# A change to a kernel

A Trainium2 kernel in Tile for eight cores. Each change is traced through the code before it is run; then its result is given, and at the end why.

## The inputs

From the reference program:

~~~python
D_MODEL = 1024
BATCH = 1
SEQ = 1024
DEPTH = 2
HEAD_DIM = 64
N_MIX_HEADS = D_MODEL // HEAD_DIM
HEADS_A = (3 * N_MIX_HEADS) // 8
HEADS_B = (3 * N_MIX_HEADS) // 8
HEADS_C = N_MIX_HEADS - HEADS_A - HEADS_B
Q_LORA = D_MODEL // 4
KV_LORA = D_MODEL // 8
QK_NOPE = HEAD_DIM
QK_ROPE = HEAD_DIM // 2
V_DIM_A = HEAD_DIM
DILATED_PAIRS = ((128, 1), (512, 4), (2048, 16))
GRID_W = 64
NA_ROWS = 8
NA_COLS = 16
NA_QCOLS = 16
NA_KCOLS = 2 * NA_COLS
D_FF = 4 * D_MODEL
ROPE_THETA = 10000.0
Q_BLOCK = 128
NORM_EPS = 1e-6
NEG_INF = -1e30
COLS_A = Q_LORA + KV_LORA + QK_ROPE
COLS_B = 3 * HEADS_B * HEAD_DIM
COLS_C = 3 * HEADS_C * HEAD_DIM
IN_COLS = COLS_A + COLS_B + COLS_C
WIDTH_A = HEADS_A * V_DIM_A
WIDTH_B = HEADS_B * HEAD_DIM
WIDTH_C = HEADS_C * HEAD_DIM
MIX_WIDTH = WIDTH_A + WIDTH_B + WIDTH_C
kernel_name = "hybrid_mla_dilated_natten_encoder"
_drawn_inputs = setup_float32
def setup_float32(seed: int = 0) -> dict:
    key = jax.random.key(0)
    ks = jax.random.split(key, 16)
    def normal(k, shape, scale):
        return jax.random.normal(k, shape, dtype=jnp.float32) * scale
    def gain(k, shape):
        return 1.0 + 0.02 * jax.random.normal(k, shape, dtype=jnp.float32)
    return {
        "x": normal(ks[0], (BATCH, SEQ, D_MODEL), 1.0),
        "g_mix": gain(ks[1], (DEPTH, D_MODEL)),
        "w_in": normal(ks[2], (DEPTH, D_MODEL, IN_COLS), D_MODEL ** -0.5),
        "q_norm": gain(ks[3], (DEPTH, Q_LORA)),
        "w_uq": normal(ks[4], (DEPTH, Q_LORA, HEADS_A * (QK_NOPE + QK_ROPE)), Q_LORA ** -0.5),
        "kv_norm": gain(ks[5], (DEPTH, KV_LORA)),
        "w_ukv": normal(ks[6], (DEPTH, KV_LORA, HEADS_A * (QK_NOPE + V_DIM_A)), KV_LORA ** -0.5),
        "rpb": normal(ks[7], (DEPTH, HEADS_C, 2 * NA_ROWS - 1, 2 * NA_COLS - 1), 0.1),
        "out_norm_a": gain(ks[8], (DEPTH, WIDTH_A)),
        "out_norm_b": gain(ks[9], (DEPTH, WIDTH_B)),
        "out_norm_c": gain(ks[10], (DEPTH, WIDTH_C)),
        "w_out": normal(ks[11], (DEPTH, MIX_WIDTH, D_MODEL), MIX_WIDTH ** -0.5),
        "g_mlp": gain(ks[12], (DEPTH, D_MODEL)),
        "w_mlp_in": normal(ks[13], (DEPTH, D_MODEL, D_FF), D_MODEL ** -0.5),
        "w_mlp_out": normal(ks[14], (DEPTH, D_FF, D_MODEL), D_FF ** -0.5),
        "g_final": gain(ks[15], (D_MODEL,)),
    }
def setup_float32(seed=0):
    import zlib
    import numpy as np
    out = dict(_drawn_inputs(seed))
    spreads = {}
    factors = {'q_norm': 6.867,
     'kv_norm': 3.184,
     'out_norm_a': 5.173,
     'out_norm_b': 5.138,
     'out_norm_c': 5.828,
     'g_mlp': 3.05,
     'g_final': 2.871}
    for name, (base, spread) in spreads.items():
        noise = np.random.default_rng([zlib.crc32(name.encode()), seed]).standard_normal(out[name].shape)
        drawn = base * np.exp(spread * noise) if base else spread * noise
        out[name] = jnp.asarray(drawn.astype(out[name].dtype))
    for name, factor in factors.items():
        out[name] = (out[name] * factor).astype(out[name].dtype)
    return out
def setup_inputs():
    return {k: jnp.asarray(v).astype(jnp.bfloat16) for k, v in setup_float32(0).items()}
~~~

## The kernel

This version passes the check below. Parts that the changes do not touch are left out, as marked.

~~~python
import numpy as np
import ml_dtypes
import concourse.bass as bass
from concourse import mybir
F32 = mybir.dt.float32
F16 = mybir.dt.float16
BF = mybir.dt.bfloat16
AF = mybir.ActivationFunctionType
OP = mybir.AluOpType
AX = mybir.AxisListType
NEG = -1e30
HS = 32.0
# ... lines 13 to 20 left out
def _tables():
# ... lines 22 to 32 left out
    mc = np.where(ok, 0.0, NEG).reshape(1024, 640)
# ... lines 34 to 38 left out
    rope = np.concatenate(cols, 1).astype(np.float32)
    zz = np.zeros((64, 127))
# ... lines 41 to 45 left out
def kernel(tc, ins, outs):
# ... lines 47 to 59 left out
    win_g = first_block(nc.gpsimd.partition_id())
    slot_v = nc.s_assert_within(9 + 2 * first_block(pid_v) - 2 * pid_v, 1, 9)
    with tc.sbuf_pool(name="const", bufs=1) as cp, tc.sbuf_pool(name="wts", bufs=1) as wp, \
            tc.sbuf_pool(name="work", bufs=1) as sp, tc.sbuf_pool(name="work2", bufs=2) as sp2, \
            tc.psum_pool(name="pbig", bufs=3) as pb, tc.psum_pool(name="psm", bufs=1) as ps, tc.psum_pool(name="pacc", bufs=1) as pacc:
        def big(dt=F32, shape=(128, 1024), name="big"):
            return pb.tile(list(shape), dt, name=name, tag="big")
        def sm(dt=F32, shape=(128, 512), name="sm"):
            return ps.tile(list(shape), dt, name=name, tag="sm")
        def acc():
            return pacc.tile([128, 512], F32, name="acc", tag="acc")
        x_bf = sp2.tile([128, 1024], BF, name="x_bf", tag="hn")
        nc.sync.dma_start(out=x_bf[:], in_=ins["x"][0])
        ident_b = cp.tile([128, 128], BF, name="ident_b")
# ... lines 74 to 82 left out
        W = {}
        def load_wi(l, nms, gate=None):
            wi = ins["w_in"][l]
            src = {"A": (0, 416), "Bk": (800, 384), "Bv": (1184, 384), "Bq": (416, 384),
                   "Cqk": (1568, 512), "Cv": (2080, 256)}
            for nm in nms:
# ... lines 89 to 94 left out
                else:
                    c0, n = src[nm]
# ... lines 97 to 104 left out
        def load_rest(l, gate):
            W["o"] = wp.tile([128, 8, 1024], BF, name="w_o")
            W["m1"] = wp.tile([128, 8, 512], BF, name="w_m1")
            W["m2"] = wp.tile([128, 4, 1024], BF, name="w_m2")
# ... lines 109 to 120 left out
        zz = cp.tile([64, 127], BF, name="zz")
        nc.sync.dma_start(out=zz[:], in_=zz_d[:, :])
        maskc = cp.tile([128, 10, 64], BF, name="maskc")
# ... lines 124 to 139 left out
        def rstd_of(ss, scale=None, eps=1e-6):
            r = sp2.tile([128, 1], F32, name="rs_r", bufs=3)
            t = sp2.tile([128, 1], F32, name="rs_t", bufs=3)
            if scale is None:
                nc.vector.tensor_scalar(t[:], ss, 1e-6, None, op0=OP.add)
            else:
                nc.vector.tensor_scalar(t[:], ss, scale, eps, op0=OP.mult, op1=OP.add)
            nc.gpsimd.tensor_tensor(r[:], t[:], mhalf[:], op=OP.pow)
            return r
        def rstd_mix(ss, scale):
            return rstd_of(ss, scale / HS ** 2, 1e-6 / HS ** 2)
        junk = sp.tile([128, 1024], BF, name="junk")
        def meansq(ap, n, acc_out, part=None):
            w = n if part is None else part
            nc.scalar.activation(junk[:, 0:w], ap, AF.Square, scale=float(n ** -0.5), accum_out=acc_out)
        ss0 = sp2.tile([128, 1], F32, name="ss")
        meansq(x_bf[:], 1024, ss0[:])
        r_mix = rstd_mix(ss0[:], 1.0)
        gain_ps = sm(BF, (128, 62))
        nc.tensor.transpose(gain_ps[:], gain_bf[:], ident_b[0:62, 0:62])
# ... lines 160 to 162 left out
        nc.vector.tensor_scalar(gmix[:], gain_ps[:, 0:16], 1 / HS, None, op0=OP.mult)
        def gcol(nm, l):
            r0, n = gains[nm]
            return gain[:, r0 + l * n:r0 + (l + 1) * n]
        x_sb = sp.tile([128, 1024], F32, name="x_sb")
        nc.gpsimd.tensor_scalar(x_sb[:], x_bf[:], 1 / HS, None, op0=OP.mult)
        locA = sp.tile([128, 1158], F16, name="locA")
        nc.gpsimd.memset(locA[:], 1.0)
        locBk = sp.tile([128, 384], F16, name="locBk")
        locBv = sp.tile([128, 384], F16, name="locBv")
        locC = sp.tile([128, 512], F16, name="locC")
        mc = cp.tile([128, 4, 10, 64], BF, name="mc")
        rpt = cp.tile([64, 4, 10], BF, name="rpt")
        rpf = cp.tile([64, 4, 20], BF, name="rpf")
        nc.vector.memset(rpf[:], 0.0)
        def warm(n, src):
            t = acc()
            for _ in range(n):
                nc.tensor.matmul(t[:], ident_b[:], src, start=True, stop=True)
        def bias_head(l):
            tr = sm(BF, (31, 60))
            nc.tensor.transpose(tr[:], rpb_sb[:, l, :], ident_b[0:60, 0:60])
            trv = tr[:].rearrange("u (h r) -> u h r", h=4)
# ... lines 186 to 191 stand in the diff
            for j in range(8):
                c = c0 + j
                for a in range(2):
                    nc.tensor.matmul(pt[64 * a:64 * a + 64, j, :, :], zz[32 * a:32 * a + 31, 63 - c:127 - c], rpt[32 * a:32 * a + 31], start=(j == 0), stop=True, skip_group_check=True)
            nc.vector.tensor_tensor(mc[:, :, :, c0:c0 + 8], pt.rearrange("p c h j -> p h j c"), maskc[:, :, c0:c0 + 8].unsqueeze(1).broadcast_to([128, 4, 10, 8]), op=OP.add)
        def rope(dst, src, nh, half, tab, eng, r=None):
            cs = rope_t[:, tab:tab + half]
            sn = rope_t[:, tab + half:tab + 2 * half]
            sm_ = rope_t[:, tab + 2 * half:tab + 3 * half]
            t1 = sp2.tile([128, nh, 2, half], F16, name="rope1", tag="rope1_%d" % (nh * half), bufs=1)
            t2 = sp2.tile([128, nh, 2, half], F16, name="rope2", tag="rope2_%d" % (nh * half), bufs=1)
            def mul(o, i, a):
                a = a.unsqueeze(1).broadcast_to([128, nh, half])
                if r is None:
                    nc.vector.tensor_tensor(o, i, a, op=OP.mult)
                else:
                    nc.vector.scalar_tensor_tensor(o, i, r, a, op0=OP.mult, op1=OP.mult)
            mul(t1[:, :, 0, :], src[:, :, 0, :], cs)
            mul(t2[:, :, 0, :], src[:, :, 1, :], sm_)
            mul(t1[:, :, 1, :], src[:, :, 1, :], cs)
            mul(t2[:, :, 1, :], src[:, :, 0, :], sn)
            eng.tensor_tensor(dst, t1[:], t2[:], op=OP.add)
        TA_Q, TA_K, TB_Q, TB_K = 0, 48, 96, 192
        warm(6, ident_b[:].unsqueeze(1).broadcast_to([128, 4, 128]))
        for l in range(2):
            if l == 0:
                hT = sp.tile([128, 8, 128], F16, name="hT", tag="hT")
                for t in range(2):
                    tp = sm(BF, (128, 4, 128)) if t else big(BF, (128, 4, 128))
                    for j in range(4):
                        nc.tensor.transpose(tp[:, j, :], x_bf[:, 512 * t + 128 * j:512 * t + 128 * j + 128], ident_b[:])
                    nc.vector.tensor_tensor(hT[:, 4 * t:4 * t + 4, :], tp[:], gmix[:, 4 * t:4 * t + 4].unsqueeze(2).broadcast_to([128, 4, 128]), op=OP.mult)
            def proj(dst, w):
                for c in range(8):
                    nc.tensor.matmul(dst, hT[:, c, :], w[:, c, :], start=(c == 0), stop=(c == 7))
            qTA = sp.tile([128, 6, 128], F16, name="qTA")
            qTB = sp.tile([128, 3, 128], F16, name="qTB")
            qTC = sp.tile([128, 2, 128], F16, name="qTC")
            gatA = sp.tile([128, 8, 1158], F16, name="gatA", tag="gA")
            gatBk = sp.tile([128, 8, 384], F16, name="gatBk", tag="gBk")
            gatBv = sp.tile([128, 8, 384], F16, name="gatBv", tag="gBv")
            gatC = sp.tile([128, 8, 512], F16, name="gatC", tag="gC")
            gatC24 = gatC[:].rearrange("p b (s f) -> p (b s) f", s=2)
            locCv = locC[:].rearrange("p (s f) -> p s f", s=2)
            def hv(ap, nh, half):
                return ap.rearrange("p (h t f) -> p h t f", h=nh, t=2)
            with tc.collective(replica_groups=GROUPS, shared_outs=[gatA[:], gatBk[:], gatBv[:], gatC[:]], sems=4) as cc:
                def gather(i, gat, loc):
                    cc.remote_dma_broadcast_einops(gat, loc[:], remote_sem=cc.sems[i], repeat="R p f -> S p R f")
                    cc.wait_inc(cc.sems[i], 16, acquire=[gat])
                def transposes(dst, src, n, w=128):
# ... lines 243 to 347 stand in the diff
                    if cs[0] == 0:
                        pC["k"] = acc()
                    for c in cs:
                        nc.tensor.matmul(pC["k"][:], hT[:, c, :], W["Cqk"][:, c, :], start=(c == 0), stop=(c == 7))
                def keys_C2():
                    nc.scalar.activation(krC[:], pC["k"][:], AF.Copy, scale=r_mix[:])
                def keys_C3():
                    pv = acc()
                    proj(pv[:, 0:256], W["Cv"])
                    nc.scalar.activation(locCv[:, :, 128:256], pv[:, 0:256].rearrange("p (s f) -> p s f", s=2), AF.Copy, scale=r_mix[:])
                def keys_C4():
                    tk = sm(F16, (128, 4, 128))
                    transposes(tk, krC, 4)
# ... lines 361 to 369 stand in the diff
                    nc.vector.tensor_scalar(rqs[:], pA["rq"][:], float(96 ** -0.5), None, op0=OP.mult)
                    wv = W["uq"][:].rearrange("p c (h d) -> p c h d", d=96)
                    qn = acc()
                    for c in range(2):
                        nc.tensor.matmul(qn[:, 0:384], caT[:, c, :], wv[:, c, :, 0:64], start=(c == 0), stop=(c == 1))
                    qp = sm()
                    for c in range(2):
                        nc.tensor.matmul(qp[:, 0:192], caT[:, c, :], wv[:, c, :, 64:96], start=(c == 0), stop=(c == 1))
                    nc.scalar.activation(qrow[:, :, 0:64], qn[:, 0:384].rearrange("p (h d) -> p h d", d=64), AF.Copy, scale=rqs[:])
                    rope(qrow[:, :, 64:96].rearrange("p h (t f) -> p h t f", t=2), hv(qp[:, 0:192], 6, 16), 6, 16, TA_Q, nc.vector, pA["rq"][:])
                def queries_A2():
                    tpq = sm(F16, (128, 6, 128))
                    transposes(tpq, qrow[:].rearrange("p h d -> p (h d)"), 6, 96)
                    nc.vector.tensor_copy(qTA[0:96, :, :], tpq[0:96, :, :])
                kw = {}
                st_C = {}
                o_all = sp.tile([128, 1024], F32, name="o_all")
                mixT = sp.tile([128, 8, 128], F16, name="mixT")
                oacc = {}
                rsum = {}
                def div(nm, c0, h0, n, den):
                    d = 65 if nm == "A" else 64
                    o = oacc[nm]
                    rc = sp2.tile([128, n], F32, name="rc", tag="rc", bufs=2)
                    nc.vector.reciprocal(rc[:], den)
                    nc.vector.tensor_tensor(o_all[:, c0:c0 + 64 * n].rearrange("p (h d) -> p h d", d=64), o[:, 0:d * n].rearrange("p (h d) -> p h d", d=d)[:, :, 0:64], rc[:].unsqueeze(2).broadcast_to([128, n, 64]), op=OP.mult)
                def norm_stages(nm, c0, n):
                    st = {}
                    def f1():
                        ss = sp2.tile([128, 1], F32, name="ss")
                        meansq(o_all[:, 128 * c0:128 * (c0 + n)], 128 * n, ss[:])
                        st["r"] = rstd_of(ss[:])
                    def f2():
                        st["on"] = sp2.tile([128, 128 * n], F16, name="on", tag="on")
                        nc.vector.tensor_scalar(st["on"][:], o_all[:, 128 * c0:128 * (c0 + n)], st["r"][:], None, op0=OP.mult)
                    def f3():
                        tp = sm(F16, (128, n, 128))
                        transposes(tp, st["on"], n)
                        nc.vector.tensor_tensor(mixT[:, c0:c0 + n, :], tp[:], gcol(nm, l).unsqueeze(2).broadcast_to([128, n, 128]), op=OP.mult)
                    return [f1, f2, f3]
                def unit_A(h):
                    st = {}
                    def f0():
                        S = big()
# ... lines 414 to 421 left out
                    def f1b():
                        T = big()
# ... lines 424 to 435 left out
                def unit_BC(nm, i):
                    st = {}
                    B = nm == "B"
                    nk, nb, nh = (1024, 8, 6) if B else (640, 5, 4)
                    qT = qTB if B else qTC
                    def f0(mid=lambda: None):
                        S = [big(), big()]
                        w = nk // 2
                        for t in range(2):
                            for a in range(2):
                                lo = 64 * a
                                rhs = gatBk[lo:lo + 64, 4 * t:4 * t + 4, 128 * i:128 * i + 128] if B else kw[0][lo:lo + 64, 5 * t:5 * t + 5, 64 * i:64 * i + 64]
                                nc.tensor.matmul(S[a][:, 512 * t:512 * t + w], qT[lo:lo + 64, i, :], rhs, start=True, stop=True)
                        st["s"] = []
                        for a in range(2):
                            sx = sp2.tile([128, 2, w], F32, name="sx", tag="sx", bufs=4)
                            m = sp2.tile([128, 1], F32, name="m", tag="m", bufs=6)
                            msk = (mb[:] if B else mc[:, 2 * i + a].rearrange("p r c -> p (r c)")).rearrange("p (t f) -> p t f", t=2)
                            nc.vector.tensor_tensor_reduce(out=sx[:], in0=S[a][:].rearrange("p (t f) -> p t f", t=2)[:, :, 0:w], in1=msk, scale=-1.0, scalar=3e38, op0=OP.add, op1=OP.min, accum_out=m[:])
# ... lines 455 to 457 left out
                    def e(a):
                        if i == 0 and a == 0:
                            rsum[nm] = sp2.tile([128, 6], F32, name="rsum", tag="rsum", bufs=2)
                        if a == 0:
                            st["P"], st["PT"] = [], {}
                        sx, m = st["s"][a]
                        P = sp2.tile([128, nk], F16, name="P", tag="P", bufs=4)
                        nc.scalar.activation(P[:], sx[:].rearrange("p t f -> p (t f)"), AF.Exp, bias=m[:], scale=-1.0, accum_out=rsum[nm][:, 2 * i + a:2 * i + a + 1])
                        st["P"].append(P)
                    def tr(a):
                        tp = (big if a else sm)(F16, (128, 8, 128))
                        for j in range(nb):
                            nc.tensor.transpose(tp[:, j, :], st["P"][a][:, 128 * j:128 * j + 128], ident[:])
                        PT = sp2.tile([128, 8, 128], F16, name="PT", tag="PT", bufs=4)
                        (nc.scalar.copy if a and B and i < 2 else nc.vector.tensor_copy)(PT[:, 0:nb], tp[:, 0:nb])
                        st["PT"][a] = PT
                    def av(a):
                        if i == 0 and a == 0:
                            oacc[nm] = acc()
                        o = oacc[nm]
                        PT = st["PT"][a]
                        h = 2 * i + a
                        for j in range(nb):
                            rhs = gatBv[:, j, 64 * h:64 * h + 64] if B else gatC24[:, bass.ds(2 * win_t + 2 * j + h // 2, 1), 128 + 64 * (h % 2):192 + 64 * (h % 2)]
                            nc.tensor.matmul(o[:, 64 * h:64 * h + 64], PT[:, j, :], rhs, start=(j == 0), stop=(j == nb - 1), skip_group_check=True)
                        if h == nh - 1:
                            div(nm, 384 if B else 768, 0, nh, rsum[nm][:, 0:nh])
                    return [f0, e, tr, av]
                Bu = [unit_BC("B", i) for i in range(3)]
                Au = [unit_A(h) for h in range(6)]
# ... lines 488 to 494 stand in the diff
                        keys_C1(range(0, 4))
                        Bu[0][E](0)
                        Bu[1][S](lambda: (keys_C1(range(4, 8)), Bu[0][T](0)))
                        Bu[0][E](1)
                        keys_C2()
                        Bu[1][E](0)
# ... lines 501 to 538 stand in the diff
                    Cu[0][E](0)
                    Bu[2][T](1)
                    Bu[2][V](0)
                    Cu[0][E](1)
                    Cu[1][S]()
                    Bu[2][V](1)
                    load_rest(l, o_all[0:1, 384:385])
                    Cu[0][T](0)
                    Cu[1][E](0)
                    Cu[0][T](1)
                    Cu[1][E](1)
                    nB[0]()
                    Au[0][0]()
                    Cu[0][V](0)
                    Cu[0][V](1)
                    Cu[1][T](0)
                    Cu[1][T](1)
                    Au[1][0]()
                    nB[1]()
                    Au[0][1]()
                    Cu[1][V](0)
                    Cu[1][V](1)
# ... lines 561 to 565 left out
                    if l:
                        tpx = sm(BF, (128, 8, 128))
                        for c in range(8):
                            nc.tensor.transpose(tpx[:, c, :], xTn[:, c, :], ident_b[:])
                        nc.scalar.activation(x_sb[:], tpx[:].rearrange("p c q -> p (c q)"), AF.Copy, scale=r_x[:])
# ... lines 571 to 634 left out
            with tc.collective(replica_groups=GROUPS, shared_outs=[hga[:], yrt[0][:], yrt[1][:], yrt[2][:]] + ([W["o"][:]] if l else []), sems=12 if l else 8) as cc:
                def send(t):
                    cc.remote_dma_broadcast_einops(hg[t].rearrange("p r c q -> p r (c q)"), h2T[:, 2 * t:2 * t + 2, :].rearrange("p c q -> p (c q)"), remote_sem=cc.sems[t], repeat="R p f -> S p R f")
# ... lines 638 to 687 left out
                def sum_tokens(t):
# ... lines 689 to 693 left out
                    sq = ft[t]["sq"] = sp2.tile([128, 8, 32], BF, name="sqt", tag="sq", bufs=3)
                    xg = ft[t]["xg"] = sp2.tile([128, 8, 32], BF, name="xg", tag="on")
                    pxv = px[:, 0:256].rearrange("p (c i) -> p c i", c=8)
# ... lines 697 to 704 left out
                        nc.tensor.matmul(ss, st["sq"][:, c, :], ones[:], start=(c == 0), stop=(c == 7), skip_group_check=True, tile_position=(0, lo))
# ... lines 706 to 713 left out
                def store_tokens(t):
                    lo = 32 * t
                    og = W["o"][lo:lo + 32]
                    cc.remote_dma_broadcast_einops(og, ob[lo:lo + 32, :], remote_sem=cc.sems[8 + t], repeat="R p f -> S p R f")
# ... lines 718 to 721 left out
                with tc.manual_schedule(engines={mybir.EngineType.PE, mybir.EngineType.Activation, mybir.EngineType.DVE, mybir.EngineType.Pool}):
# ... lines 723 to 746 left out
                    def exchange(t, y):
                        cc.remote_dma_broadcast_einops(yr[t], y[:], remote_sem=cc.sems[4 + t], rearrange="R p S f -> S p R f")
                        cc.wait_inc(cc.sems[4 + t], 16, acquire=[yr[t]])
                    if l == 0:
                        for t in range(4):
                            y = sp2.tile([128, 8, 256], BF, name="y", tag="sx", bufs=4)
                            yc = y[:].rearrange("p r (c q) -> p r c q", c=2)
                            for c in range(2):
# ... lines 755 to 762 left out
                                if t == 0 and c == 0:
                                    pR = sm()
                                    nc.tensor.matmul(pR[:, 0:128], ones_f[:], dR[:], start=True, stop=True)
                                    R_bc = sp.tile([128, 128], F32, name="R_bc", tag="o_all")
                                    nc.vector.tensor_copy(R_bc[:], pR[:, 0:128])
                    else:
                        zv = zT[:].rearrange("p f (r t i) -> p f r t i", t=4, i=32)
                        ys = [sp2.tile([128, 8, 256], BF, name="y", tag="sx", bufs=4) for t in range(4)]
                        def mm2(t, h):
                            yc = ys[t][:].rearrange("p r (c i) -> p c r i", c=8)
                            py = big(F32, (128, 4, 256))
                            for k in range(4):
                                for f in range(4):
                                    nc.tensor.matmul(py[:, k, :], W["m2"][:, f, 512 * h + 128 * k:512 * h + 128 * k + 128], zv[:, f, :, t, :], start=(f == 0), stop=(f == 3))
                            for k in range(0, 4, 2):
                                (nc.scalar.copy if k else nc.vector.tensor_copy)(yc[:, 4 * h + k:4 * h + k + 2], py[:, k:k + 2, :].rearrange("p c (r i) -> p c r i", i=32))
# ... lines 779 to 784 left out
                        sum_tokens(0)
                        mm2(2, 1)
                        scale_tokens(0)
                        store_tokens(0)
                        mm2(3, 0)
                        sum_tokens(1)
                        mm2(3, 1)
                        scale_tokens(1)
                        store_tokens(1)
                        for t in range(2, 4):
                            sum_tokens(t)
                            scale_tokens(t)
                            store_tokens(t)
            if l == 0:
                hT = sp.tile([128, 8, 128], F16, name="hT", tag="hT")
                xTn = sp.tile([128, 8, 128], BF, name="xTn")
                with tc.manual_schedule(engines={mybir.EngineType.PE, mybir.EngineType.Activation, mybir.EngineType.DVE}):
                    px = {}
                    sps = sm()
                    def sum_x(t):
                        px[t] = big() if t % 3 else acc()
                        nc.tensor.matmul(px[t][:, 0:256], ident_b[:], xT[:, 2 * t:2 * t + 2, :], start=True, stop=False)
# ... lines 807 to 817 stand in the diff
                            nc.tensor.matmul(sps[:, 0:1], sq[:, c, :], ones[:], start=(t == 0 and c == 0), stop=(t == 3 and c == 1))
# ... lines 819 to 836 stand in the diff
~~~

## The check

Each version is built for the chip and then run in the instruction-level simulator with its race detector on. The run must end, and the outputs must be finite and agree with the reference within bounds. A version can fail by a data race, a semaphore race, a deadlock, NaN or inf, wrong values, a read of memory that it has not written, or a refusal by the build. The simulator fills memory that was never written with NaN and refuses most reads of bytes that still belong to an earlier tile. Tile gives a tile its slot at its first write; tiles of one tag take their slots in the order in which the code first writes them, while other ready work may be reordered; a deadlock over slots is found when the kernel is built. The race detector takes semaphore waits and drains, with what follows from them, as order. Queue order serves between TensorE's matmuls and transposes, except in the row-tile case below; on another engine it does not order a compute instruction's write after an earlier compute instruction's read, whatever the distance. It also counts as data races, when nothing orders them, two engines on one PSUM bank and 32-partition quadrant, reads included; two matmuls from different row tiles of one tiling mode into one bank and quadrant; and two Pool instructions in which different Q7 cores both read or both write the same 16 partitions, the cores being counted from each operand's start partition. A wait on an engine's compute instruction covers its earlier compute instructions. Most reads of SBUF or PSUM bytes last written under another tensor's name are refused, padding included.

## Change 1, to the kernel above

~~~diff
--- before.py
+++ after.py
@@ -186,6 +186,15 @@
             nc.vector.tensor_copy(rpf[0:31, :, 2:17], trv)
             nc.vector.tensor_copy(rpf[32:63, :, 3:18], trv)
             nc.vector.tensor_copy(rpt[:], rpf[:, :, bass.ds(slot_v, 10)])
+        def bias_chunk_act(k, tmp):
+            c0 = 8 * k
+            pt = tmp()[:, 0:320].rearrange("p (c h j) -> p c h j", c=8, h=4)
+            nc.tensor.matmul(pt, ident_b[:], maskc[:, :, c0:c0 + 8].rearrange("p j c -> p c j").unsqueeze(2).broadcast_to([128, 8, 4, 10]), start=True, stop=False, skip_group_check=True)
+            for j in range(8):
+                c = c0 + j
+                for a in range(2):
+                    nc.tensor.matmul(pt[64 * a:64 * a + 64, j, :, :], zz[32 * a:32 * a + 31, 63 - c:127 - c], rpt[32 * a:32 * a + 31], start=False, stop=True, skip_group_check=True)
+            nc.scalar.copy(mc[:, :, :, c0:c0 + 8], pt.rearrange("p c h j -> p h j c"))
         def bias_chunk(k, tmp):
             c0 = 8 * k
             pt = tmp()[:, 0:320].rearrange("p (c h j) -> p c h j", c=8, h=4)
@@ -243,105 +252,124 @@
                     for j in range(n):
                         nc.tensor.transpose(dst[0:w, j, :], src[:, w * j:w * j + w], ident[:])
                 with tc.manual_schedule(engines={mybir.EngineType.PE, mybir.EngineType.Activation, mybir.EngineType.DVE, mybir.EngineType.Pool}):
+                    pA = {}
                     krB = sp.tile([128, 384], F16, name="krB")
-                    krq = sp.tile([128, 384], F16, name="qrB")
                     can = sp.tile([128, 384], F16, name="can")
                     ssa = sp2.tile([128, 2], F32, name="ssa")
                     krow = sp.tile([128, 6, 96], F16, name="krow")
                     kpe = sp2.tile([128, 32], F16, name="kpe")
                     caT = sp.tile([128, 3, 128], F16, name="caT")
-                    pA = {}
-                    def B_rope(dst, src, tab):
-                        rope(hv(dst[:], 6, 32), hv(src[:, 0:384], 6, 32), 6, 32, tab, nc.vector, r_mix[:])
-                    def B_keys():
-                        tk = sm(F16, (128, 3, 128))
-                        transposes(tk, krB, 3)
-                        nc.vector.tensor_copy(locBk[:], tk[:].rearrange("p h q -> p (h q)"))
-                        gather(1, gatBk[:], locBk)
-                    def B_queries():
-                        pq = big()
-                        proj(pq[:, 0:384], W["Bq"])
-                        B_rope(krq, pq, TB_Q)
-                    def B_queries_T():
-                        tq = sm(F16, (128, 3, 128))
-                        transposes(tq, krq, 3)
-                        nc.vector.tensor_copy(qTB[:], tq[:])
-                    def A_latent(tmp):
-                        pA["a"] = tmp()
-                        proj(pA["a"][:, 0:160], W["A"][:, :, 256:416])
-                    def A_latent_copy():
-                        nc.scalar.activation(can[:, 256:384], pA["a"][:, 0:128], AF.Copy, scale=r_mix[:])
-                        meansq(can[:, 256:384], 128, ssa[:, 1:2])
-                    def A_rope():
-                        pe = pA["a"][:, 128:160].rearrange("p (a t f) -> p a t f", a=1, t=2)
-                        rope(kpe[:].rearrange("p (a t f) -> p a t f", a=1, t=2), pe, 1, 16, TA_K, nc.vector, r_mix[:])
-                        pA["rk"] = rstd_of(ssa[:, 1:2])
-                        nc.vector.tensor_copy(krow[:, :, 64:96], kpe[:].unsqueeze(1).broadcast_to([128, 6, 32]))
-                    def A_latent_T(tmp):
-                        tpa = tmp(F16, (128, 1, 128))
-                        transposes(tpa, can[:, 256:384], 1)
-                        nc.scalar.activation(caT[:, 2, :], tpa[:, 0, :], AF.Copy, scale=gcol("kv_norm", l))
-                    def A_expand():
-                        kv = big()
-                        for t in range(2):
-                            nc.tensor.matmul(kv[:, 512 * t:512 * t + 384], caT[:, 2, :], W["ukv"][:, 0, 384 * t:384 * t + 384], start=True, stop=True)
-                        kvv = kv[:].rearrange("p (t f) -> p t f", t=2)[:, :, 0:384].rearrange("p t (h d) -> p t h d", d=128)
-                        nc.scalar.activation(locA[:, 768:1158].rearrange("p (t h d) -> p t h d", t=2, d=65)[:, :, :, 0:64], kvv[:, :, :, 64:128], AF.Copy, scale=pA["rk"][:])
-                        nc.vector.tensor_scalar(krow[:].rearrange("p (t h) d -> p t h d", t=2)[:, :, :, 0:64], kvv[:, :, :, 0:64], pA["rk"][:], None, op0=OP.mult)
-                    def A_query_latent(tmp):
-                        paq = tmp()
-                        proj(paq[:, 0:256], W["A"][:, :, 0:256])
-                        nc.scalar.activation(can[:, 0:256], paq[:, 0:256], AF.Copy, scale=r_mix[:])
-                    def A_keys():
-                        tpk = sm(F16, (128, 6, 128))
-                        transposes(tpk, krow[:].rearrange("p h d -> p (h d)"), 6, 96)
-                        nc.vector.tensor_copy(locA[0:96, 0:768], tpk[0:96, :, :].rearrange("p h q -> p (h q)"))
-                        gather(0, gatA[:], locA)
-                    def A_query_T(tmp):
-                        meansq(can[:, 0:256], 256, ssa[:, 0:1])
-                        pA["rq"] = rstd_of(ssa[:, 0:1])
-                        tpa = tmp(F16, (128, 2, 128))
-                        transposes(tpa, can[:, 0:256], 2)
-                        for j in range(2):
-                            nc.scalar.activation(caT[:, j, :], tpa[:, j, :], AF.Copy, scale=gcol("q_norm", l)[:, j:j + 1])
+                    krq = sp.tile([128, 384], F16, name="qrB")
                     if l == 0:
                         bias_head(0)
                         pk = big()
                         proj(pk[:, 0:384], W["Bk"])
-                        B_rope(krB, pk, TB_K)
+                        rope(hv(krB[:], 6, 32), hv(pk[:, 0:384], 6, 32), 6, 32, TB_K, nc.vector, r_mix[:])
                         bias_chunk(0, acc)
                         bias_chunk(1, sm)
                         pv = big()
                         proj(pv[:, 0:384], W["Bv"])
                         nc.scalar.activation(locBv[:], pv[:, 0:384], AF.Copy, scale=r_mix[:])
                         gather(3, gatBv[:], locBv)
-                        A_latent(big)
-                        B_keys()
+                        pa = big()
+                        proj(pa[:, 0:160], W["A"][:, :, 256:416])
+                        tk = sm(F16, (128, 3, 128))
+                        transposes(tk, krB, 3)
+                        nc.vector.tensor_copy(locBk[:], tk[:].rearrange("p h q -> p (h q)"))
+                        gather(1, gatBk[:], locBk)
                         bias_chunk(2, acc)
                         bias_chunk(3, sm)
-                        A_latent_copy()
-                        A_rope()
+                        nc.scalar.activation(can[:, 256:384], pa[:, 0:128], AF.Copy, scale=r_mix[:])
+                        meansq(can[:, 256:384], 128, ssa[:, 1:2])
+                        rope(kpe[:].rearrange("p (a t f) -> p a t f", a=1, t=2), pa[:, 128:160].rearrange("p (a t f) -> p a t f", a=1, t=2), 1, 16, TA_K, nc.vector, r_mix[:])
+                        rk = rstd_of(ssa[:, 1:2])
+                        nc.vector.tensor_copy(krow[:, :, 64:96], kpe[:].unsqueeze(1).broadcast_to([128, 6, 32]))
                         load_wi(0, ["Cqk", "Cv", "uq"], krow[0:1, 0, 64:65])
                         bias_chunk(4, acc)
                         bias_chunk(5, sm)
-                        A_latent_T(big)
+                        tpa = big(F16, (128, 1, 128))
+                        transposes(tpa, can[:, 256:384], 1)
+                        nc.scalar.activation(caT[:, 2, :], tpa[:, 0, :], AF.Copy, scale=gcol("kv_norm", l))
                         bias_chunk(6, acc)
                         bias_chunk(7, sm)
-                        B_queries()
-                        A_expand()
-                        A_query_latent(big)
-                        B_queries_T()
-                        A_keys()
-                        A_query_T(big)
+                        pq = big()
+                        proj(pq[:, 0:384], W["Bq"])
+                        rope(hv(krq[:], 6, 32), hv(pq[:, 0:384], 6, 32), 6, 32, TB_Q, nc.vector, r_mix[:])
+                        kv = big()
+                        for t in range(2):
+                            nc.tensor.matmul(kv[:, 512 * t:512 * t + 384], caT[:, 2, :], W["ukv"][:, 0, 384 * t:384 * t + 384], start=True, stop=True)
+                        kvv = kv[:].rearrange("p (t f) -> p t f", t=2)[:, :, 0:384].rearrange("p t (h d) -> p t h d", d=128)
+                        nc.scalar.activation(locA[:, 768:1158].rearrange("p (t h d) -> p t h d", t=2, d=65)[:, :, :, 0:64], kvv[:, :, :, 64:128], AF.Copy, scale=rk[:])
+                        nc.vector.tensor_scalar(krow[:].rearrange("p (t h) d -> p t h d", t=2)[:, :, :, 0:64], kvv[:, :, :, 0:64], rk[:], None, op0=OP.mult)
+                        paq = big()
+                        proj(paq[:, 0:256], W["A"][:, :, 0:256])
+                        nc.scalar.activation(can[:, 0:256], paq[:, 0:256], AF.Copy, scale=r_mix[:])
+                        tq = sm(F16, (128, 3, 128))
+                        transposes(tq, krq, 3)
+                        nc.vector.tensor_copy(qTB[:], tq[:])
+                        tpk = sm(F16, (128, 6, 128))
+                        transposes(tpk, krow[:].rearrange("p h d -> p (h d)"), 6, 96)
+                        nc.vector.tensor_copy(locA[0:96, 0:768], tpk[0:96, :, :].rearrange("p h q -> p (h q)"))
+                        gather(0, gatA[:], locA)
+                        meansq(can[:, 0:256], 256, ssa[:, 0:1])
+                        rq = rstd_of(ssa[:, 0:1])
+                        tpa = big(F16, (128, 2, 128))
+                        transposes(tpa, can[:, 0:256], 2)
+                        for j in range(2):
+                            nc.scalar.activation(caT[:, j, :], tpa[:, j, :], AF.Copy, scale=gcol("q_norm", l)[:, j:j + 1])
+                        pA["rq"] = rq
                     else:
-                        B_rope(krB, pk1, TB_K)
+                        rope(hv(krB[:], 6, 32), hv(pk1[:, 0:384], 6, 32), 6, 32, TB_K, nc.vector, r_mix[:])
                         nc.scalar.activation(locBv[:], pv1[:, 0:384], AF.Copy, scale=r_mix[:])
-                        B_keys()
+                        tk = sm(F16, (128, 3, 128))
+                        transposes(tk, krB, 3)
+                        nc.vector.tensor_copy(locBk[:], tk[:].rearrange("p h q -> p (h q)"))
+                        gather(1, gatBk[:], locBk)
                         gather(3, gatBv[:], locBv)
-                        B_queries()
-                        A_latent(acc)
-                        A_latent_copy()
-                        B_queries_T()
+                        proj_part(pq1[:, 0:384], W["Bq"], range(3, 8))
+                        pa = acc()
+                        proj(pa[:, 0:160], W["A"][:, :, 256:416])
+                        nc.scalar.activation(can[:, 256:384], pa[:, 0:128], AF.Copy, scale=r_mix[:])
+                        meansq(can[:, 256:384], 128, ssa[:, 1:2])
+                        rope(hv(krq[:], 6, 32), hv(pq1[:, 0:384], 6, 32), 6, 32, TB_Q, nc.vector, r_mix[:])
+                        rk = rstd_of(ssa[:, 1:2])
+                        tpa = sm(F16, (128, 1, 128))
+                        transposes(tpa, can[:, 256:384], 1)
+                        nc.scalar.activation(caT[:, 2, :], tpa[:, 0, :], AF.Copy, scale=gcol("kv_norm", l))
+                        tq = big(F16, (128, 3, 128))
+                        transposes(tq, krq, 3)
+                        nc.vector.tensor_copy(qTB[:], tq[:])
+                        rope(kpe[:].rearrange("p (a t f) -> p a t f", a=1, t=2), pa[:, 128:160].rearrange("p (a t f) -> p a t f", a=1, t=2), 1, 16, TA_K, nc.vector, r_mix[:])
+                        kv = big()
+                        for t in range(2):
+                            nc.tensor.matmul(kv[:, 512 * t:512 * t + 384], caT[:, 2, :], W["ukv"][:, 0, 384 * t:384 * t + 384], start=True, stop=True)
+                        kvv = kv[:].rearrange("p (t f) -> p t f", t=2)[:, :, 0:384].rearrange("p t (h d) -> p t h d", d=128)
+                        nc.scalar.activation(locA[:, 768:1158].rearrange("p (t h d) -> p t h d", t=2, d=65)[:, :, :, 0:64], kvv[:, :, :, 64:128], AF.Copy, scale=rk[:])
+                def A_expand():
+                    nc.vector.tensor_copy(krow[:, :, 64:96], kpe[:].unsqueeze(1).broadcast_to([128, 6, 32]))
+                    nc.vector.tensor_scalar(krow[:].rearrange("p (t h) d -> p t h d", t=2)[:, :, :, 0:64], kvv[:, :, :, 0:64], rk[:], None, op0=OP.mult)
+                def A_keys():
+                    tpk = sm(F16, (128, 6, 128))
+                    transposes(tpk, krow[:].rearrange("p h d -> p (h d)"), 6, 96)
+                    nc.vector.tensor_copy(locA[0:96, 0:768], tpk[0:96, :, :].rearrange("p h q -> p (h q)"))
+                    gather(0, gatA[:], locA)
+                def A_query_latent():
+                    paq = acc()
+                    proj(paq[:, 0:256], W["A"][:, :, 0:256])
+                    pA["q"] = paq
+                def A_query_copy():
+                    nc.scalar.activation(can[:, 0:256], pA["q"][:, 0:256], AF.Copy, scale=r_mix[:])
+                    meansq(can[:, 0:256], 256, ssa[:, 0:1])
+                def A_query_rstd():
+                    pA["rq"] = rstd_of(ssa[:, 0:1])
+                def A_query_T():
+                    tpa = sm(F16, (128, 2, 128))
+                    transposes(tpa, can[:, 0:256], 2)
+                    for j in range(2):
+                        nc.scalar.activation(caT[:, j, :], tpa[:, j, :], AF.Copy, scale=gcol("q_norm", l)[:, j:j + 1])
+                def key_window():
+                    kw[0] = sp.tile([128, 10, 128], F16, name="kwin", tag="hT")
+                    nc.gpsimd.tensor_copy(kw[0][:], gatC24[:, bass.ds(2 * win_g, 10), 0:128])
                 krC = sp.tile([128, 512], F16, name="krC")
                 pC = {}
                 def keys_C1(cs):
@@ -361,9 +389,6 @@
                     nc.vector.tensor_copy(locCv[:, :, 0:128].rearrange("p s (i f) -> p s i f", i=2), tk[:, 2:4].rearrange("p i (s f) -> p s i f", s=2))
                     nc.vector.tensor_scalar(qTC[:], tk[:, 0:2], 0.125, None, op0=OP.mult)
                     gather(2, gatC[:], locC)
-                def keys_win():
-                    kw[0] = sp.tile([128, 10, 128], F16, name="kwin", tag="hT")
-                    nc.gpsimd.tensor_copy(kw[0][:], gatC24[:, bass.ds(2 * win_g, 10), 0:128])
                 qrow = sp.tile([128, 6, 96], F16, name="qrow")
                 def queries_A1():
                     rqs = sp2.tile([128, 1], F32, name="rqs")
@@ -488,7 +513,7 @@
                 Cu = [unit_BC("C", i) for i in range(2)]
                 nB = norm_stages("out_norm_b", 3, 3)
                 nC = norm_stages("out_norm_c", 6, 2)
-                with tc.manual_schedule(engines={mybir.EngineType.PE, mybir.EngineType.Activation, mybir.EngineType.DVE, mybir.EngineType.Pool}):
+                with tc.manual_schedule(engines={mybir.EngineType.PE, mybir.EngineType.Activation, mybir.EngineType.DVE}):
                     S, E, T, V = 0, 1, 2, 3
                     if l == 0:
                         Bu[0][S]()
@@ -501,38 +526,46 @@
                         keys_C3()
                         Bu[0][T](1)
                         keys_C4()
+                        key_window()
                         Bu[1][E](1)
+                        queries_A1()
+                        Bu[2][S](queries_A2)
+                        Bu[0][V](0)
+                        Bu[0][V](1)
+                        Bu[1][T](0)
+                        Bu[2][E](0)
+                        Bu[1][T](1)
+                        Bu[1][V](0)
+                        Bu[2][E](1)
                     else:
-                        Bu[0][S](A_rope)
-                        A_latent_T(sm)
-                        keys_C1(range(0, 4))
+                        Bu[0][S](A_expand)
+                        keys_C1(range(0, 8))
                         Bu[0][E](0)
-                        Bu[1][S](lambda: Bu[0][T](0))
+                        keys_C2()
                         Bu[0][E](1)
-                        keys_C1(range(4, 8))
-                        keys_C2()
+                        keys_C3()
+                        Bu[1][S](lambda: (keys_C4(), Bu[0][T](0)))
                         Bu[1][E](0)
                         Bu[0][T](1)
-                        keys_C3()
-                        keys_C4()
+                        A_keys()
+                        A_query_latent()
+                        key_window()
                         Bu[1][E](1)
-                        A_expand()
-                        A_query_latent(sm)
-                        A_keys()
-                        A_query_T(sm)
-                    queries_A1()
-                    Bu[2][S](queries_A2)
-                    Bu[0][V](0)
-                    Bu[0][V](1)
-                    Bu[1][T](0)
-                    Bu[2][E](0)
-                    Bu[1][T](1)
-                    Bu[1][V](0)
-                    if l:
-                        for k in range(4, 8):
-                            bias_chunk(k, sm)
-                    Bu[2][E](1)
-                    keys_win()
+                        A_query_copy()
+                        Bu[2][S](lambda: (A_query_rstd(), bias_chunk_act(4, acc)))
+                        A_query_T()
+                        Bu[2][E](0)
+                        Bu[1][T](0)
+                        queries_A1()
+                        Bu[1][T](1)
+                        queries_A2()
+                        Bu[2][E](1)
+                        bias_chunk_act(5, sm)
+                        Bu[0][V](0)
+                        Bu[0][V](1)
+                        bias_chunk_act(6, big)
+                        bias_chunk_act(7, sm)
+                        Bu[1][V](0)
                     Cu[0][S]()
                     Bu[1][V](1)
                     Bu[2][T](0)
@@ -807,11 +840,11 @@
                         for s in range(8):
                             nc.tensor.matmul(px[t][:, 0:256], ident_b[:], yr[t][:, s, :], start=False, stop=(s == 7))
                         pxv = px[t][:, 0:256].rearrange("p (c q) -> p c q", c=2)
-                        sq = sp2.tile([128, 2, 128], BF, name="sq", bufs=3)
-                        nc.scalar.activation(sq[:], pxv, AF.Square)
+                        nc.scalar.copy(xTn[:, 2 * t:2 * t + 2, :], pxv)
+                        sq = sp2.tile([128, 2, 128], BF, name="sq", bufs=4)
+                        nc.scalar.activation(sq[:], xTn[:, 2 * t:2 * t + 2, :], AF.Square)
                         for c in range(2):
                             nc.vector.scalar_tensor_tensor(hT[:, 2 * t + c, :], pxv[:, c, :], gmix[:, 8 + 2 * t + c:9 + 2 * t + c], R_bc[:], op0=OP.mult, op1=OP.mult)
-                        nc.scalar.copy(xTn[:, 2 * t:2 * t + 2, :], pxv)
                         return sq
                     def sum_sq(t, sq):
                         for c in range(2):
@@ -819,18 +852,15 @@
                     def proj_part(dst, w, cs):
                         for c in cs:
                             nc.tensor.matmul(dst, hT[:, c, :], w[:, c, :], start=(c == 0), stop=(c == 7))
-                    s0 = sum_x(0)
-                    s1 = sum_x(1)
-                    s2 = sum_x(2)
-                    sum_sq(0, s0)
-                    sum_sq(1, s1)
+                    sqs = [sum_x(t) for t in range(4)]
+                    for t in range(3):
+                        sum_sq(t, sqs[t])
                     pk1 = big()
-                    proj_part(pk1[:, 0:384], W["Bk"], range(0, 3))
-                    sum_sq(2, s2)
-                    s3 = sum_x(3)
-                    proj_part(pk1[:, 0:384], W["Bk"], range(3, 6))
-                    sum_sq(3, s3)
+                    proj_part(pk1[:, 0:384], W["Bk"], range(0, 6))
+                    sum_sq(3, sqs[3])
                     proj_part(pk1[:, 0:384], W["Bk"], range(6, 8))
                     pv1 = big()
                     proj_part(pv1[:, 0:384], W["Bv"], range(0, 8))
+                    pq1 = big()
+                    proj_part(pq1[:, 0:384], W["Bq"], range(0, 3))
                 r_mix = rstd_of(sps[:, 0:1], RR[:], 1e-6 / HS ** 2)
~~~

### Trace

1. Hunks in order.
 - `bias_chunk_act`: an identity matmul puts `maskc` into PSUM, the `zz`/`rpt` matmuls add with `start=False`, ScalarE copies to `mc`.
 - First schedule: helpers are inlined. For l=1, `pq1`, the latent and `kv` come earlier (tags big, acc, sm). `A_expand`, `A_keys`, the `A_query_*` helpers and `key_window` are new or changed.
 - `keys_win` is removed; `key_window` replaces it (tag hT).
 - Second schedule: Pool leaves the managed engines; l=1 order is changed; chunks 4..7 use acc, sm, big, sm.
 - `sum_x`: `xTn` is copied first, the square reads `xTn`, `sq` has bufs=4.
 - Tail: all `sum_x` calls come first; `pq1` is added, with Bq chunks 0..2.

2. Is `bias_chunk_act` right in values? `start=True` over 320 columns on 128 partitions clears the bank's bits and sets those of these columns. Later matmuls with `start=False` add, since a matmul without `first_mm` accumulates where the bit is set, as the Trainium skill's PSUM page states. For j=0, a=0, `pt[0:64, 0, :, :]` receives 40 columns; a=1 goes to partitions 64–127; j=7 ends at column 320. The sum per element is -1e30 or 0 from one identity term, plus the bias. No infinity enters, so 0 × -1e30 gives no NaN. The result matches the old `tensor_tensor` add.

3. Are its operands legal? `maskc[:, :, c0:c0+8]` becomes p, c(8, step 1), h(4, step 0), j(10, step 64): three free dims, 320 columns, one bank. `pt` as p c h j is contiguous. The copy output has steps 640, 64, 1 and its input 10, 1, 40, also three free dims. With `big`, columns 0:320 lie in the first of two banks. ScalarE may read PSUM and write bf16 to SBUF.

4. Can row tiles collide there? `zz[0:31]` has row tile 0 and writes quadrants 0–1; `zz[32:63]` has row tile 32 and writes quadrants 2–3. These two never share a quadrant. The identity matmul spans all rows and does share banks with both, but it runs in the full-array mode, and the detector's rule concerns row tiles of one tiling mode. MATMULs also start and complete in program order. The rule as stated does not reach this pair; it remains the least familiar access.

5. Tail slots. acc: `px[0]`, then `px[3]`. big: `px[1]`, `px[2]`, `pk1`, `pv1`, `pq1`. `px[3]` needs the ScalarE copy and VectorE products of `px[0]`, which need only earlier PE work and `R_bc`. `pv1` and `pq1` need the readers of `px[1]` and `px[2]`, all issued in `sum_x`. Four `sq` live at once fit bufs=4. `sps` starts at t=0,c=0 and stops at t=3,c=1 in its own sm bank, so the `pk1` start between them clears another bank. No wait turns back on itself.

6. `sq` now carries bufs=4, while `sum_tokens` asks for `tag="sq", bufs=3` in the same pool. If the name is the default tag, one tag has two counts. Would the builder refuse? The Trainium skill does not say, and no printed line decides it. In space the extra buffer is 512 bytes. In l=1 three or four slots both serve `sum_tokens`, as the earlier tiles have all been read by then. This is left as a residual risk.

7. Is `xTn` written before the square? `nc.scalar.copy(xTn[...], pxv)` precedes `AF.Square` on that same slice; Tile orders the read after the write. Squaring the bf16 value changes the sum of 1024 squares by rounding only.

8. `pq1`: chunks 0..2 with `start` at c=0, then `proj_part(..., range(3, 8))` continues with c=7 stopping. It alone owns its tile, so its bits survive. `hT` is the same tile and `W["Bq"]` names the same tile, since no load is printed between the tail and its old use.

9. l=1 first schedule, big: `pk1`, `pv1`, `pq1`, `tq`, `kv`. `tq` needs `pk1` free, by the krB rope, first on VectorE. `kv` needs `pv1` free, by the `locBv` copy, first on ScalarE. sm: `sps`, `tk`, `tpa`; `tpa` needs the `locBk` copy, earlier on VectorE. acc: `pa` after `px[3]`. `kv` stays live for `A_expand`, and `rk`, `kvv`, `kpe` are set in this branch.

10. l=1 second schedule, big by hand. `Bu[0]` S takes the slots of `pq1` and `tq`, both read already. `Bu[1]` S takes those of `kv` (after `A_expand`) and the first score tile. `Bu[0][T](1)` takes the second score tile's. `Bu[2]` S takes `Bu[1]`'s two. `Bu[1][T](1)` takes that of `Bu[0][T](1)`, freed by a ScalarE copy. Chunk 6 takes one of `Bu[2]`'s. `A_expand` needs no PE work after `kv`, so even with lines 455–457 unseen, the `mid` place cannot block `Bu[1]`.

11. acc: `pC["k"]`, `pv`, `paq`, chunk 4, `qn`, then `oacc["B"]` from `Bu[0][V](0)`. Each predecessor's ScalarE read stands before the next writer. Chunks 5..7 avoid acc while `oacc` holds it. sm: `tk`, `Bu[0][T](0)`, `tpk`, query `tpa`, `Bu[1][T](0)`, `qp`, `tpq`, chunk 5, chunk 7. Each reader is issued before the next PE writer; VectorE's rope from `qp` precedes its `qTA` copy. No inversion appears.

12. Rotating SBUF tags: P bufs=4: `Bu[2]`'s P tiles reuse `Bu[0]`'s, transposed by then. PT's fifth is `Bu[2][T](0)`, after `Bu[0][V](0)`. sx's fifth follows `Bu[0][E]`. `rs_r` holds `r_mix`, `rk`, `rq`; the next is `nB`, after all `r_mix` readers.

13. `kwin` takes hT's slot. Does anything read hT afterwards? l=0: `keys_C1` and `keys_C3` precede `key_window`, and `paq` belongs to the first schedule. l=1: `A_query_latent` stands directly before it. Its source `gatC` carries `acquire=[gat]` from `gather(2)` in `keys_C4`, which precedes it in both layers. Pool being freely ordered does not remove the dependencies; a Pool stall on `gatC` waits for sends already issued before it on every core.

14. Cross-engine reads of one bank: `pa` and `kv` are read by ScalarE and VectorE. Tile serializes same-bank accesses of two engines within a tile, so neither is a conflict. `A_expand` writes columns 64:96 and 0:64 of `krow`, all 96, before `A_keys` reads.

15. l=0 inlining keeps the old sequence: `pk`, `pv`, `pa`, `tpa`, `pq`, `kv`, `paq`, `tpa` on big, and `rk`, `rq` with the same scales. Gather semaphores keep their indices; each `gather(i)` still occurs once per collective.

16. Weighing: slots, lifetimes and values all close. The riskiest new access is the full-array matmul followed by row-tiled accumulation in one bank, closed by program order and by the differing tiling modes. The mixed `sq` buffer counts leave some doubt about the build. The forecast is that the version will pass.

Verdict before the run: it passes the check (chance of passing: 73 in 100).

### Result

The version was refused by the build.

~~~text
AssertionError: In a pool, same tags must have the same bufs, align_bytes and offset, but bufs 3 != 4 or align_bytes 32 != 32 or offset None != None for sq
~~~

## Trying a fix

Step 6 found it: both tiles are in `sp2`, where the default tag is the name `sq`. In the message 3 is the `bufs` of `sum_tokens` and 4 that of `sum_x`; alignment and offset agree. Raising `sum_tokens` to 4 keeps the four squares that the change wants live.

~~~diff
--- before.py
+++ after.py
@@ -725,5 +725,5 @@
                     for s in range(8):
                         nc.tensor.matmul(px[:, 0:256], ident_b[:], yr[t][:, s, :], start=False, stop=(s == 7))
-                    sq = ft[t]["sq"] = sp2.tile([128, 8, 32], BF, name="sqt", tag="sq", bufs=3)
+                    sq = ft[t]["sq"] = sp2.tile([128, 8, 32], BF, name="sqt", tag="sq", bufs=4)
                     xg = ft[t]["xg"] = sp2.tile([128, 8, 32], BF, name="xg", tag="on")
                     pxv = px[:, 0:256].rearrange("p (c i) -> p c i", c=8)
~~~

Both printed requests for tag `sq` now ask for 4 buffers, so the assertion has nothing left to compare. Each tile holds 512 bytes per partition, so the fourth slot adds 512 bytes and the SBUF total, partly unseen, should bear it. An extra slot only loosens waits. What remains is a second fault that the refusal hid, in the new l=1 order, `bias_chunk_act` or the freed Pool order; the traced slots make that less likely than a pass. Chance of passing: 76 in 100.

The patched version passed the check.

The run confirms that equal counts on tag `sq` cure the fault, and that the rest of change 1 passes the check, though the patched version was not run on a chip. The patch keeps the whole change and adds no order; it gives up 512 bytes per partition for a fourth slot. A tag of its own for the tile in `sum_x`, where SBUF allows, would be another mend. That the total would fit was a guess at left-out lines.

## Why change 1 failed

The rule that decides the case comes from the build's message: within a pool, one tag must have one `bufs`, one `align_bytes` and one `offset`. A tile that passes no tag is filed under its default tag, here its name. Before the change both printed `sq` requests in `sp2` said `bufs=3`, and that agreement is what protected these lines.

On a chip. The build refuses this version, so no program exists and nothing reaches a chip.

The trace in hindsight. Step 6 reached the place and let it go. It set the two requests side by side, asked whether the builder would refuse, then said that "three or four slots both serve" and left the mixture as "a residual risk". That assumed the pool could settle on either count. The printed code shows two requests for one tag's slots that cannot both be the pool's number. It also shows a habit of agreement: `rc`, `rsum`, `sx`, `m`, `P` and `PT` each write their count out, and the three printed requests for `sx` all say `bufs=4`. The wording of the assertion itself could not be read from the kernel, yet the conflict deserved the forecast, not a remainder in step 16.

Step 5's "Four `sq` live at once fit bufs=4" took the new count as granted. Its count of live tiles is right; the patched version lets the build give that count by stating it at both places.

To carry over. When a change alters a tile's `bufs`, `align_bytes`, `offset`, tag or default tag, list every tile in that pool with the same tag, counting a tile without a tag under its default tag (here the same as its name), and check that all of them agree in `bufs`, `align_bytes` and `offset`; unequal values are refused at build.
